# A change to a kernel

A Trainium2 kernel in Tile for eight cores. Each change is traced through the code before it is run; then its result is given, and at the end why.

## The inputs

From the reference program:

~~~python
D_MODEL = 2048
BATCH = 1
SEQ = 512
DEPTH = 1
GRID_W = 64
R_HEADS = 16
R_HEAD_DIM = 64
R_WIDTH = R_HEADS * R_HEAD_DIM
DECAY_LORA = 64
ICLR_LORA = 64
A_Q_HEADS = 16
A_KV_HEADS = 4
A_HEAD_DIM = 64
A_GROUP = A_Q_HEADS // A_KV_HEADS
A_WIDTH = A_Q_HEADS * A_HEAD_DIM
A_KV_WIDTH = A_KV_HEADS * A_HEAD_DIM
AXIS_DIM = A_HEAD_DIM // 2
Q_BLOCK = 128
ROPE_THETA = 10000.0
N_BRANCHES = 2
NORM_EPS = 1e-6
GN_EPS = 64e-5
SHIFT_SIZES = (R_WIDTH, R_WIDTH, R_WIDTH, 2 * DECAY_LORA, 2 * ICLR_LORA)
SHIFT_WIDTH = 3 * R_WIDTH + 2 * DECAY_LORA + 2 * ICLR_LORA
REST_SIZES = (R_WIDTH, A_WIDTH, A_KV_WIDTH, A_KV_WIDTH, A_WIDTH, N_BRANCHES * D_MODEL)
D_IN = SHIFT_WIDTH + 2 * R_WIDTH // 2 * 1 + 2 * A_WIDTH + 2 * A_KV_WIDTH + N_BRANCHES * D_MODEL - R_WIDTH + R_WIDTH // 1 * 0
kernel_name = "hybrid_rwkv7_axial_gqa_gated_block"
_first_inputs = setup_float32
_narrow_inputs = setup_float32
~~~

The reference program's inputs, by name, type and shape, before any split over the cores:

~~~text
x: bfloat16 [1, 512, 2048]
norm_g: bfloat16 [1, 2048]
w_in: bfloat16 [1, 2048, 11008]
shift_mu: bfloat16 [1, 2, 3328]
w0: bfloat16 [1, 2, 1024]
w_up: bfloat16 [1, 2, 64, 1024]
a0: bfloat16 [1, 2, 1024]
a_up: bfloat16 [1, 2, 64, 1024]
k_k: bfloat16 [1, 1024]
k_a: bfloat16 [1, 1024]
r_k: bfloat16 [1, 1024]
gn_w: bfloat16 [1, 1024]
gn_b: bfloat16 [1, 1024]
q_norm_g: bfloat16 [1, 64]
k_norm_g: bfloat16 [1, 64]
w_branch_rwkv: bfloat16 [1, 1024, 2048]
w_branch_attn: bfloat16 [1, 1024, 2048]
w_out: bfloat16 [1, 2048, 2048]
final_norm_g: bfloat16 [2048]
~~~

## The kernel

This version passes the check below.

~~~python
from contextlib import ExitStack, nullcontext
import numpy as np
import ml_dtypes
import concourse.bass as bass
import concourse.tile as tile
from concourse import mybir
from concourse.libnrt import PhysicalAddress
from concourse.masks import make_identity
from concourse.kernels.custom_comms.operand import get_peer_info
from concourse.replica_groups import logical_to_physical_core_id
BF = mybir.dt.bfloat16
F32 = mybir.dt.float32
ACT = mybir.ActivationFunctionType
ALU = mybir.AluOpType
AX = mybir.AxisListType
ALL = ("core_a", "core_b", "hbm")
GROUPS = [list(range(8))]
T, D, KT = 512, 2048, 16
NC4 = 12
KDEC = float(np.exp(-0.5))
def input_shard_spec():
    return {
        "w0": (None, None, ALL),
        "w_up": (None, None, None, ALL),
        "a0": (None, None, ALL),
        "a_up": (None, None, None, ALL),
        "k_k": (None, ALL),
        "k_a": (None, ALL),
        "r_k": (None, ALL),
        "gn_w": (None, ALL),
        "gn_b": (None, ALL),
        "w_branch_rwkv": (None, None, ALL),
        "w_branch_attn": (None, None, ALL),
        "w_out": (None, None, ALL),
        "final_norm_g": (ALL,),
    }
def _constants():
    p = np.arange(128)
    ident = np.eye(128)
    blockones = (p[:, None] // 64 == p[None, :] // 64).astype(np.float64)
    center = ident - blockones / 64.0
    perm = np.zeros((128, 128))
    for i in range(64):
        perm[2 * i + 1, 2 * i] = -1.0
        perm[2 * i, 2 * i + 1] = 1.0
    low = (p[:, None] < 64).astype(np.float64)
    dup = low * (p[:, None] == p[None, :] % 64)
    dperm = np.concatenate([perm[:, 0:64], perm[:, 0:64]], axis=1) * low
    ones64 = low * np.ones((128, 128))
    q = p % 64
    f = np.arange(64)
    masks = []
    for d in range(2):
        before = (q[:, None] < f[None, :]) if d == 0 else (q[:, None] > f[None, :])
        upto = before | (q[:, None] == f[None, :])
        after = (q[:, None] > f[None, :]) if d == 0 else (q[:, None] < f[None, :])
        masks += [-1.0 * before, 1.0 * upto, -1.0 * after]
    eye = (q[:, None] == f[None, :]).astype(np.float64)
    cb = np.concatenate([ident, blockones, center, perm, dup, dperm, ones64] + masks + [eye], axis=1)
    t = np.arange(T)
    freqs = 10000.0 ** (-np.arange(0, 32, 2, dtype=np.float64) / 32.0)
    ang = np.concatenate([(t // 64)[:, None] * freqs, (t % 64)[:, None] * freqs], axis=1)
    pair = q // 2
    cs = np.concatenate([np.cos(ang)[:, pair].T, np.sin(ang)[:, pair].T], axis=1)
    fl = np.ones((8, 66))
    fl[0, 64] = fl[7, 65] = 0.0
    return cb.astype(ml_dtypes.bfloat16), cs.astype(np.float32), fl.astype(np.float32)
def kernel(tc, ins, outs):
    nc = tc.nc
    V, A, G, PE, SP = nc.vector, nc.scalar, nc.gpsimd, nc.tensor, nc.sync
    x, w_in, out = ins["x"], ins["w_in"], outs[0]
    pid = nc.partition_id()
    cb_np, cs_np, fl_np = _constants()
    cb_d = nc.inline_tensor(cb_np, name="cbt")
    cs_d = nc.inline_tensor(cs_np, name="cst")
    fl_d = nc.inline_tensor(fl_np, name="flt")
    stack = ExitStack()
    with stack:
        sb = stack.enter_context(tc.sbuf_pool(name="sb", bufs=1))
        mmp = stack.enter_context(tc.psum_pool(name="mm", bufs=2))
        axp = stack.enter_context(tc.psum_pool(name="aux", bufs=3))
        atp = stack.enter_context(tc.psum_pool(name="atp", bufs=2))
        ptp = stack.enter_context(tc.psum_pool(name="ptp", bufs=1))
        def S(shape, name, dt=BF, tag=None, bufs=None):
            if tag is None:
                return sb.tile(shape, dt, name=name)
            return sb.tile(shape, dt, name=name, tag=tag, bufs=bufs)
        def aux(shape, dt=F32):
            return axp.tile(shape, dt, name="aux", tag="aux")
        def mmt():
            return mmp.tile([128, T], F32, name="mm", tag="mm")
        def att(shape, dt=F32):
            return atp.tile(shape, dt, name="att", tag="att")
        xw = S([66, D], "xw", tag="c4", bufs=NC4)
        flag = S([66, 1], "flag", F32)
        prow_g = S([16, 128], "prow_g")
        prow = S([10, 128], "prow")
        prow2 = S([11, 128], "prow2")
        mu = ins["shift_mu"]
        ident0 = S([128, 128], "ident0")
        make_identity(nc, ident0[:])
        ET = mybir.EngineType
        phase1 = ExitStack()
        phase1.enter_context(tc.manual_schedule(engines={ET.SP, ET.PE, ET.Activation, ET.DVE}))
        def after(bi, other):
            tc.add_manual_dep(bi.ins, getattr(other, "ins", other).name, mybir.DependencyInfo(
                mybir.DependencyClass.Sync, mybir.DependencyReason.DATA), reason="dma order")
        A.preload_act_table_set("natural_log_exp_and_others")
        junk = S([128, 1024], "junk", tag="f2", bufs=8)
        junk2 = S([128, 1024], "junk2", tag="f2", bufs=8)
        gate = [None]
        def loadw(name, parts, eng=SP):
            n = sum(c for _, c in parts)
            t = S([128, KT, n], name, tag="c4", bufs=NC4)
            o = 0
            for col, c in parts:
                bi = eng.dma_start(out=t[:, :, o:o + c],
                                   in_=w_in[0, :, bass.ds(col, c)].rearrange("(k p) c -> p k c", p=128))
                if gate[0] is not None:
                    after(bi, gate[0])
                o += c
            return t
        def load2(name, rows, nk=KT, eng=SP):
            ts = []
            for i in range(nk // 8):
                t = S([128, 8, 256], f"{name}{i}", tag="c4", bufs=NC4)
                bi = eng.dma_start(out=t[:], in_=rows[i * 1024:(i + 1) * 1024].rearrange("(k p) c -> p k c", p=128))
                if gate[0] is not None:
                    after(bi, gate[0])
                ts.append(t)
            return ts
        w_lora = load2("w_lora", w_in[0, 0:1024, 3072:3328], 8)
        SP.dma_start(out=xw[0:64, :], in_=x[0, bass.ds(pid * 64, 64), :])
        SP.dma_start(out=prow_g[:], in_=ins["norm_g"][0, :].rearrange("(a p) -> a p", p=128))
        SP.dma_start(out=flag[:], in_=fl_d[bass.ds(pid, 1), :].rearrange("o p -> p o"))
        A.dma_start(out=xw[64:65, :], in_=x[0, bass.ds((pid * 64 + (T - 1)) % T, 1), :])
        A.dma_start(out=xw[65:66, :], in_=x[0, bass.ds((pid * 64 + 64) % T, 1), :])
        for i in range(2):
            m3 = mu[0, i, 0:3072].rearrange("(j r c) -> j r c", j=3, r=8)
            A.dma_start(out=prow[3 * i:3 * i + 3, :], in_=m3[:, bass.ds(pid, 1), :].rearrange("j r c -> j (r c)"))
            A.dma_start(out=prow[6 + 2 * i:8 + 2 * i, :], in_=mu[0, i, 3072:3328].rearrange("(j c) -> j c", j=2))
        w_lora += load2("w_lorb", w_in[0, 1024:2048, 3072:3328], 8)
        w_k = loadw("w_k", [(pid * 128 + 1024, 128)])
        upw = S([128, 2, 128], "upw")
        G.dma_start(out=prow2[0:2, :], in_=ins["w0"][0])
        G.dma_start(out=prow2[2:4, :], in_=ins["a0"][0])
        for i, nm in enumerate(["k_k", "k_a", "r_k", "gn_w", "gn_b"]):
            G.dma_start(out=prow2[4 + i:5 + i, :], in_=ins[nm][0:1, :])
        for j, nm in enumerate(["q_norm_g", "k_norm_g"]):
            G.dma_start(out=prow2[9 + j:10 + j, :].rearrange("o (e c) -> o e c", e=2),
                        in_=ins[nm][0:1, :].unsqueeze(1).to_broadcast([1, 2, 64]))
        G.dma_start(out=upw[:, 0, :], in_=ins["w_up"][0].rearrange("d r c -> (d r) c"))
        G.dma_start(out=upw[:, 1, :], in_=ins["a_up"][0].rearrange("d r c -> (d r) c"))
        epsx = S([128, 1], "epsx", F32)
        V.memset(epsx[:], 1e-6)
        epsgn = S([128, 1], "epsgn", F32)
        V.memset(epsgn[:], 64e-5)
        ln220 = S([128, 1], "ln220", F32)
        V.memset(ln220[:], float(10.0 * np.log(2.0)))
        gT = S([128, 16], "gT", F32)
        pg = aux([128, 16], BF)
        PE.transpose(pg[:], prow_g[:], ident0[0:16, 0:16])
        V.tensor_copy(gT[:], pg[:])
        ssx = S([66, 2], "ssx", F32)
        rsx = S([66, 1], "rsx", F32)
        dg = S([66, 66], "dg")
        A.activation(junk[0:66, :], xw[:, 0:1024], ACT.Square, accum_out=ssx[:, 0:1])
        V.scalar_tensor_tensor(junk2[0:66, :], xw[:, 1024:2048], 1.0, xw[:, 1024:2048], ALU.mult, ALU.mult, accum_out=ssx[:, 1:2])
        V.tensor_tensor(rsx[:], ssx[:, 0:1], ssx[:, 1:2], ALU.add)
        A.activation(rsx[:], rsx[:], ACT.Ln, scale=1.0 / D, bias=epsx[0:66, :])
        A.activation(rsx[:], rsx[:], ACT.Exp, scale=-0.5)
        V.tensor_scalar(dg[:], ident0[0:66, 0:66], rsx[:], flag[:], ALU.mult, ALU.mult)
        hown = S([128, KT, 64], "hown", tag="f2", bufs=8)
        hedge = S([128, KT, 2], "hedge")
        for g in range(4):
            pt = aux([128, 4, 66])
            for k4 in range(4):
                k = g * 4 + k4
                PE.matmul(pt[:, k4, :], xw[:, k * 128:(k + 1) * 128], dg[:], start=True, stop=True)
            gs = slice(g * 4, g * 4 + 4)
            if g < 3:
                V.tensor_tensor(hown[:, gs, :], pt[:, :, 0:64], gT[:, gs].unsqueeze(2).to_broadcast([128, 4, 64]), ALU.mult)
            else:
                for k4 in range(4):
                    A.activation(hown[:, g * 4 + k4, :], pt[:, k4, 0:64], ACT.Copy, scale=gT[:, g * 4 + k4:g * 4 + k4 + 1])
            V.tensor_tensor(hedge[:, gs, :], pt[:, :, 64:66], gT[:, gs].unsqueeze(2).to_broadcast([128, 4, 2]), ALU.mult)
        NQ = 4
        hq = [S([128, 8, KT // NQ, 64], f"hq{i}") for i in range(NQ)]
        lall = S([128, 8, 128], "lall")
        oa_all = S([128, 8, T], "oa_all")
        or_all = [S([128, 8, 256], f"or_all{i}") for i in range(2)]
        PAT = "R p f -> S p R f"
        cc1 = phase1.enter_context(tc.collective(replica_groups=GROUPS, shared_outs=[t[:] for t in hq + [lall, oa_all] + or_all], sems=NQ + 4))
        for q in range(NQ):
            kq = KT // NQ
            cc1.remote_dma_broadcast_einops(hq[q][:].rearrange("p r k t -> p r (k t)"),
                                            hown[:, q * kq:(q + 1) * kq, :].rearrange("p k t -> p (k t)"),
                                            remote_sem=cc1.sems[q], repeat=PAT)
            cc1.wait_inc(cc1.sems[q], 16, acquire=[hq[q][:]])
        gate[0] = cc1.last_trigger
        w_r = loadw("w_r", [(pid * 128, 128)])
        def proj(ps, w, r0=0, nr=8, c0_=0, cn=128, run=1):
            for k in range(KT):
                wk = w[k // 8][:, k % 8, c0_:c0_ + cn] if isinstance(w, list) else w[:, k, c0_:c0_ + cn]
                with tc.high_priority() if k % run else nullcontext():
                    PE.matmul(ps.rearrange("p (r t) -> p r t", t=64), wk, hq[k // kq][:, r0:r0 + nr, k % kq, :],
                              start=(k == 0), stop=(k == KT - 1))
        ps_l = aux([128, 2, 66])
        for j in range(2):
            for k in range(KT):
                wk = w_lora[k // 8][:, k % 8, 128 * j:128 * j + 128]
                PE.matmul(ps_l[:, j, 1:65], wk, hown[:, k, :], start=(k == 0), stop=(k == KT - 1))
            for k in range(KT):
                wk = w_lora[k // 8][:, k % 8, 128 * j:128 * j + 128]
                PE.matmul(ps_l[:, j, 0:66:65], wk, hedge[:, k, :], start=(k == 0), stop=(k == KT - 1))
        A.preload_act_table_set("exp_and_others")
        par = S([128, 21], "par", F32)
        pp = att([128, 10], BF)
        PE.transpose(pp[:], prow[:], ident0[0:10, 0:10])
        V.tensor_copy(par[:, 0:10], pp[:])
        def pc(i):
            return par[:, i:i + 1]
        c0 = S([128, 5], "c0", F32)
        V.tensor_tensor(c0[:, 3:5], par[:, 6:8], par[:, 8:10], ALU.add)
        V.tensor_scalar(c0[:, 3:5], c0[:, 3:5], -1.0, 1.0, ALU.mult, ALU.add)
        lsh = S([128, 2, 64], "lsh", F32)
        lown = S([128, 2, 64], "lown")
        for j in range(2):
            A.activation(lsh[:, j, :], ps_l[:, j, 1:65], ACT.Copy, scale=c0[:, 3 + j:4 + j])
        for j in range(2):
            V.scalar_tensor_tensor(lsh[:, j, :], ps_l[:, j, 0:64], pc(6 + j), lsh[:, j, :], ALU.mult, ALU.add)
            dst = lsh if j == 0 else lown
            V.scalar_tensor_tensor(dst[:, j, :], ps_l[:, j, 2:66], pc(8 + j), lsh[:, j, :], ALU.mult, ALU.add)
        A.activation(lown[:, 0, :], lsh[:, 0, :], ACT.Tanh)
        V.tensor_tensor(c0[:, 0:3], par[:, 0:3], par[:, 3:6], ALU.add)
        V.tensor_scalar(c0[:, 0:3], c0[:, 0:3], -1.0, 1.0, ALU.mult, ALU.add)
        cc1.remote_dma_broadcast_einops(lall[:], lown[:].rearrange("p j t -> p (j t)"), remote_sem=cc1.sems[NQ], repeat=PAT)
        cc1.wait_inc(cc1.sems[NQ], 16, acquire=[lall[:]])
        gate[0] = cc1.last_trigger
        cb = S([128, cb_np.shape[1]], "cb")
        SP.dma_start(out=cb[:], in_=cb_d[:, :])
        ident, blockones, center, perm = (cb[:, i * 128:(i + 1) * 128] for i in range(4))
        dup, dperm, ones64 = (cb[0:64, i * 128:(i + 1) * 128] for i in range(4, 7))
        m0 = 7 * 128
        maskT = [cb[:, m0 + 192 * d: m0 + 192 * d + 128] for d in range(2)]
        maskN = [cb[:, m0 + 192 * d + 128: m0 + 192 * d + 192] for d in range(2)]
        eye = cb[:, m0 + 384: m0 + 448]
        w_v = loadw("w_v", [(pid * 128 + 2048, 128)])
        smk = S([128, T + 64], "smk")
        G.memset(smk[:], 1.0)
        G.memset(smk[:].rearrange("p (n t) -> p n t", t=64)[:, :, 0:1], 0.0)
        smask = [smk[:, 0:T], smk[:, 1:T + 1]]
        sh = [S([128, T], f"sh{j}", F32, tag="f2", bufs=8) for j in range(3)]
        shb = [S([128, T], f"shb{j}") for j in range(3)]
        rb, kb, vb = shb
        v3 = lambda t: t[:].rearrange("p (n t) -> p n t", t=64)
        def shift(j, ps):
            A.activation(sh[j][:], ps[:], ACT.Copy, scale=c0[:, j:j + 1])
            V.scalar_tensor_tensor(sh[j][:, 1:T], ps[:, 0:T - 1], pc(j), sh[j][:, 1:T], ALU.mult, ALU.add)
            V.scalar_tensor_tensor(shb[j][:, 0:T - 1], ps[:, 1:T], pc(3 + j), sh[j][:, 0:T - 1], ALU.mult, ALU.add)
            V.tensor_copy(shb[j][:, T - 1:T], sh[j][:, T - 1:T])
        lws, thas, cums, E1, e2s, ar, bt, kt_, keff = [], [], [], [], [], [], [], [], []
        ps_k = mmt()
        proj(ps_k[:], w_k)
        pp2 = att([128, 12], BF)
        PE.transpose(pp2[:, 0:11], prow2[:], ident0[0:11, 0:11])
        V.tensor_copy(par[:, 10:21], pp2[:, 0:11])
        half = S([128, 6], "half", F32)
        V.tensor_scalar(half[:, 0:4], par[:, 10:14], 0.5, None, ALU.mult)
        V.tensor_scalar(half[:, 4:5], pc(15), 0.5, None, ALU.mult)
        V.tensor_scalar(half[:, 5:6], pc(15), -0.5, 1.0, ALU.mult, ALU.add)
        qg8 = S([128, 1], "qg8", F32)
        V.tensor_scalar(qg8[:], pc(19), 0.125, None, ALU.mult)
        pws, pas = [], []
        for d in range(2):
            rows = slice(64 * d, 64 * d + 64)
            pw = aux([128, T])
            PE.matmul(pw[:].rearrange("p (r t) -> p r t", r=8), upw[rows, 0, :], lall[rows, :, 0:64], start=True, stop=True)
            pws.append(pw)
        for d in range(2):
            rows = slice(64 * d, 64 * d + 64)
            pa = aux([128, T])
            PE.matmul(pa[:].rearrange("p (r t) -> p r t", r=8), upw[rows, 1, :], lall[rows, :, 64:128], start=True, stop=True)
            pas.append(pa)
        w_q = loadw("w_q", [(pid * 128 + 4352, 128)])
        kvh = pid // 2
        w_kv = loadw("w_kv", [(kvh * 64 + 5376, 64), (kvh * 64 + 5632, 64)])
        cs = S([128, 2 * T], "cs", F32, tag="PTc", bufs=1)
        after(SP.dma_start(out=cs[:], in_=cs_d[:, :]), gate[0])
        cosT, sinT = cs[:, 0:T], cs[:, T:2 * T]
        shift(1, ps_k)
        for d in range(2):
            lw = S([128, T], f"lw{d}", F32, tag="f2", bufs=8)
            A.activation(lw[:], pws[d][:], ACT.Tanh, scale=0.5, bias=half[:, d:d + 1])
            lws.append(lw)
        ksqr = S([128, T], "ksqr", tag="b1", bufs=8)
        A.activation(ksqr[:], kb[:], ACT.Square, scale=pc(14))
        for d in range(2):
            tha = S([128, T], f"tha{d}", tag="b1", bufs=8)
            A.activation(tha[:], pas[d][:], ACT.Tanh, scale=0.5, bias=half[:, 2 + d:3 + d])
            thas.append(tha)
        inv = [S([128, T], f"inv{i}", F32, tag="f2", bufs=8) for i in range(3)]
        pkk = aux([128, T])
        PE.matmul(pkk[:], blockones, ksqr[:], start=True, stop=True)
        ps_r = mmt()
        proj(ps_r[:], w_r)
        for d in range(2):
            V.tensor_scalar(lws[d][:], lws[d][:], -0.5 * KDEC, -0.5 * KDEC, ALU.mult, ALU.add)
            cum = S([128, T], f"cum{d}", F32, tag="f2", bufs=8)
            if d == 0:
                V.tensor_tensor_scan(cum[:], smask[0], lws[d][:], 0.0, ALU.mult, ALU.add)
                V.tensor_scalar(inv[0][:], pkk[:], 1e-24, None, ALU.max)
            else:
                V.tensor_tensor_scan(cum[:, ::-1], smk[:, T:0:-1], lws[d][:, ::-1], 0.0, ALU.mult, ALU.add)
            cums.append(cum)
            e1 = S([128, 8, 65], f"e1{d}")
            G.memset(e1[:, :, 64 * d:64 * d + 1], 1.0)
            E1.append(e1)
            e2s.append(S([128, T], f"e2{d}", tag="b1", bufs=8))
        A.preload_act_table_set("natural_log_exp_and_others")
        A.activation(inv[0][:], inv[0][:], ACT.Ln, scale=float(2.0 ** 20))
        A.activation(inv[0][:], inv[0][:], ACT.Exp, scale=-0.5, bias=ln220[:])
        kkn = S([128, T], "kkn")
        V.scalar_tensor_tensor(kkn[:], kb[:], pc(14), inv[0][:], ALU.mult, ALU.mult)
        for d in range(2):
            o = 1 - d
            A.activation(E1[d][:, :, o:o + 64], v3(cums[d]), ACT.Exp)
            A.activation(e2s[d][:], cums[d][:], ACT.Exp, scale=-1.0)
        for d in range(2):
            o = 1 - d
            tha, e1, e2 = thas[d], E1[d], e2s[d]
            inc, exc = e1[:, :, o:o + 64], e1[:, :, 1 - o:65 - o]
            ar_d = S([128, 2, 8, 64], f"ar{d}")
            sg = S([128, T], f"sg{d}", tag="b1", bufs=8)
            V.tensor_scalar(sg[:], tha[:], 0.5, 0.5, ALU.mult, ALU.add)
            bt_d = S([128, T], f"bt{d}")
            V.tensor_tensor(sg[:], sg[:], kkn[:], ALU.mult)
            V.tensor_tensor(bt_d[:], sg[:], e2[:], ALU.mult)
            V.tensor_tensor(ar_d[:, 0], v3(kkn), exc, ALU.mult)
            if d == 0:
                shift(0, ps_r)
            V.tensor_tensor(ar_d[:, 1], v3(rb), inc, ALU.mult)
            ke = S([128, T], f"ke{d}")
            G.tensor_scalar(ke[:], tha[:], half[:, 4:5], half[:, 5:6], ALU.mult, ALU.add)
            G.tensor_tensor(ke[:], ke[:], kb[:], ALU.mult)
            kt_d = S([128, T], f"kt{d}")
            (V if d == 0 else G).tensor_tensor(kt_d[:], ke[:], e2[:], ALU.mult)
            ar.append(ar_d); bt.append(bt_d); kt_.append(kt_d); keff.append(ke)
        phase1.close()
        w_zr = loadw("w_zr", [(pid * 128 + 3328, 128)])
        w_za = loadw("w_za", [(pid * 128 + 5888, 128)])
        w_ga = load2("w_ga", w_in[0, :, bass.ds(pid * 256 + 8960, 256)])
        w_gr = load2("w_gr", w_in[0, :, bass.ds(pid * 256 + 6912, 256)])
        (wb_a,) = load2("wb_a", ins["w_branch_attn"][0], 8)
        (wb_r,) = load2("wb_r", ins["w_branch_rwkv"][0], 8)
        w_o = load2("w_o", ins["w_out"][0])
        xo = S([128, 4, 256], "xo")
        after(SP.dma_start(out=xo[:], in_=x[0, :, bass.ds(pid * 256, 256)].rearrange("(i p) c -> p i c", p=128)), gate[0])
        gf = S([128, 256], "gf")
        after(SP.dma_start(out=gf[:], in_=ins["final_norm_g"][:].unsqueeze(0).to_broadcast([128, 256])), gate[0])
        vt = S([128, 4, 128], "vt")
        RW = [S([128, 2, 2, 4, 2, 64], f"RW{d}", tag="rw4", bufs=4) for d in range(2)]
        RH = [t[:, 0] for t in RW]
        WUs = [t[:, 1] for t in RW]
        btt = [S([128, 4, 128], f"btt{d}") for d in range(2)]
        ktt = [S([128, 4, 128], f"ktt{d}") for d in range(2)]
        def tr4(srcs):
            p_ = aux([128, 4, 128], BF)
            for b in range(4):
                PE.transpose(p_[:, b, :], srcs(b), ident)
            return p_
        O_loc = S([128, 8, 64], "oloc", F32)
        Rp = [S([128, 8, 64], f"Rp{d}") for d in range(2)]
        PTm = [S([128, 8, 64], f"PTm{d}") for d in range(2)]
        Qh = [S([128, 8, 64], f"Qh{d}", F32) for d in range(2)]
        units = [(h, b, cp) for b in range(4) for cp in range(2) for h in range(2)]
        dunits = [(h, b, cp) for h in range(2) for b in range(4) for cp in range(2)]
        AM, KM, NM, XT = [], [], [], []
        for d in range(2):
            ar_d, bt_d, kt_d = ar[d], bt[d], kt_[d]
            AK = S([128, 2, 2, 4, 2, 64], f"AK{d}", tag="rw4", bufs=4)
            AM_d, KM_d = AK[:, 0], AK[:, 1]
            N_d = S([128, 2, 4, 64], f"N{d}", tag=f"P{d}", bufs=2)
            hs = lambda h: slice(64 * h, 64 * h + 64)
            pBA = [aux([128, 4, 2, 64]) for _ in range(2)]
            for h, b, cp in units:
                n = 2 * b + cp
                PE.matmul(pBA[h][hs(cp), b, :, :], bt_d[hs(h), n * 64:n * 64 + 64], ar_d[hs(h), :, n, :], start=True, stop=True)
            for h in range(2):
                V.tensor_tensor(AM_d[:, h].rearrange("p b s t -> p b (s t)"), pBA[h][:].rearrange("p b s t -> p b (s t)"),
                                maskT[d].unsqueeze(1).to_broadcast([128, 4, 128]), ALU.mult)
            pAB = [aux([128, 4, 64]) for _ in range(2)]
            for h, b, cp in units:
                n = 2 * b + cp
                PE.matmul(pAB[h][hs(cp), b, :], ar_d[hs(h), 0, n, :], bt_d[hs(h), n * 64:n * 64 + 64], start=True, stop=True)
            for h in range(2):
                V.tensor_tensor(N_d[:, h], pAB[h][:], maskN[d].unsqueeze(1).to_broadcast([128, 4, 64]), ALU.mult)
            pKA = [aux([128, 4, 2, 64]) for _ in range(2)]
            for h, b, cp in units:
                n = 2 * b + cp
                PE.matmul(pKA[h][hs(cp), b, :, :], kt_d[hs(h), n * 64:n * 64 + 64], ar_d[hs(h), :, n, :], start=True, stop=True)
            for h in range(2):
                A.copy(KM_d[:, h], pKA[h][:])
                kv_ = KM_d[:, h].rearrange("p b s t -> p b (s t)")
                G.tensor_tensor(kv_, kv_, maskT[d].unsqueeze(1).to_broadcast([128, 4, 128]), ALU.mult)
            AM.append(AM_d); KM.append(KM_d); NM.append(N_d)
            p_ = tr4(lambda b: ar_d[:, 0, 2 * b:2 * b + 2, :].rearrange("p n t -> p (n t)"))
            A.copy(RH[d][:, :, :, 0, :].rearrange("p h b k -> p b h k"), p_[:].rearrange("p b (h k) -> p b h k", h=2))
            p_ = tr4(lambda b: bt_d[:, b * 128:(b + 1) * 128])
            A.copy(btt[d][:], p_[:])
            p_ = tr4(lambda b: kt_d[:, b * 128:(b + 1) * 128])
            A.copy(ktt[d][:], p_[:])
        ps_v = mmt()
        proj(ps_v[:], w_v)
        shift(2, ps_v)
        p_ = tr4(lambda b: vb[:, b * 128:(b + 1) * 128])
        A.copy(vt[:], p_[:])
        hs = lambda h: slice(64 * h, 64 * h + 64)
        cur = []
        for d in range(2):
            X0 = S([128, 2, 4, 64], f"X{d}_0", tag=f"X{d}", bufs=2)
            V.tensor_tensor(X0[:].rearrange("p h b t -> p (h b) t"), AM[d][:, :, :, 0, :].rearrange("p h b t -> p (h b) t"),
                            eye.unsqueeze(1).to_broadcast([128, 8, 64]), ALU.add)
            cur.append((NM[d][:], AM[d][:, :, :, 0, :], X0))
        for j in range(5):
            for d in range(2):
                Pc, PTc, Xc = cur[d]
                pP = aux([128, 2, 4, 64])
                for h, b, cp in dunits:
                    PE.matmul(pP[hs(cp), h, b, :], PTc[hs(cp), h, b, :], Pc[hs(cp), h, b, :], start=True, stop=True)
                Pn = S([128, 2, 4, 64], f"P{d}_{j}", tag=f"P{d}", bufs=2)
                A.copy(Pn[:], pP[:])
                PTn = None
                if j < 4:
                    pPT = aux([128, 2, 4, 64])
                    for h, b, cp in dunits:
                        PE.matmul(pPT[hs(cp), h, b, :], Pc[hs(cp), h, b, :], PTc[hs(cp), h, b, :], start=True, stop=True)
                    PTn_t = S([128, 2, 4, 64], f"PT{d}_{j}", tag=f"PT{d}", bufs=2)
                    (A.copy if d == 0 else V.tensor_copy)(PTn_t[:], pPT[:])
                    PTn = PTn_t[:]
                pX = aux([128, 2, 4, 64])
                for h, b, cp in dunits:
                    PE.matmul(pX[hs(cp), h, b, :], Pn[hs(cp), h, b, :], Xc[hs(cp), h, b, :], start=True, stop=True)
                Xn = S([128, 2, 4, 64], f"X{d}_{j + 1}", tag=f"X{d}", bufs=2)
                V.tensor_tensor(Xn[:], pX[:], Xc[:], ALU.add)
                cur[d] = (Pn[:], PTn, Xn)
        for d in range(2):
            pZ = aux([128, 2, 4, 64])
            for h, b, cp in dunits:
                PE.matmul(pZ[hs(cp), h, b, :], KM[d][hs(cp), h, b, 0, :], vt[hs(cp), b, hs(h)], start=True, stop=True)
            A.copy(RH[d][:, :, :, 1, :], pZ[:])
        Sst = [S([128, 8, 64], f"Sst{d}") for d in range(2)]
        for d in range(2):
            XTd, WU = cur[d][2], WUs[d]
            for h in range(2):
                pW = aux([128, 4, 2, 64])
                for b in range(4):
                    for cp in range(2):
                        PE.matmul(pW[hs(cp), b, :, :], XTd[hs(cp), h, b, :], RH[d][hs(cp), h, b, :, :], start=True, stop=True)
                if h == 0:
                    A.copy(WU[:, h], pW[:])
                else:
                    V.tensor_copy(WU[:, h], pW[:])
        pair = lambda t: t.rearrange("p (b c) t -> p b c t", c=2)
        Dcs = []
        for d in range(2):
            WU = WUs[d]
            pRP = [aux([128, 2, 4, 64]) for _ in range(2)]
            for b in range(4):
                for h in range(2):
                    for cp in range(2):
                        PE.matmul(pRP[cp][hs(h), 0, b, :], WU[hs(cp), h, b, 0, :], AM[d][hs(cp), h, b, 1, :], start=True, stop=True)
                        PE.matmul(pRP[cp][hs(h), 1, b, :], WU[hs(cp), h, b, 0, :], btt[d][hs(cp), b, hs(h)], start=True, stop=True)
            dcol = 64 if d == 0 else 0
            Dcs.append(pair(E1[d][:, :, dcol:dcol + 1]))
            for cp in range(2):
                V.tensor_tensor(pair(PTm[d][:])[:, :, cp, :], eye.unsqueeze(1).to_broadcast([128, 4, 64]), pRP[cp][:, 1], ALU.subtract)
                V.tensor_tensor(pair(Rp[d][:])[:, :, cp, :], pair(ar[d][:, 1])[:, :, cp, :], pRP[cp][:, 0], ALU.subtract)
        orders = [list(range(8)), list(range(7, -1, -1))]
        Ol_v = pair(O_loc[:])
        for d in range(2):
            WU = WUs[d]
            pQO = [aux([128, 2, 4, 64]) for _ in range(2)]
            for b in range(4):
                for h in range(2):
                    for cp in range(2):
                        U0 = WU[hs(cp), h, b, 1, :]
                        vv = vt[hs(cp), b, hs(h)]
                        PE.matmul(pQO[cp][hs(h), 0, b, :], btt[d][hs(cp), b, hs(h)], U0, start=True, stop=False)
                        PE.matmul(pQO[cp][hs(h), 0, b, :], ktt[d][hs(cp), b, hs(h)], vv, start=False, stop=True)
                        PE.matmul(pQO[cp][hs(h), 1, b, :], U0, AM[d][hs(cp), h, b, 1, :], start=True, stop=False)
                        PE.matmul(pQO[cp][hs(h), 1, b, :], vv, KM[d][hs(cp), h, b, 1, :], start=False, stop=True)
            for cp in range(2):
                V.tensor_tensor(pair(Qh[d][:])[:, :, cp, :], pQO[cp][:, 0], Dcs[d][:, :, cp, :].to_broadcast([128, 4, 64]), ALU.mult)
                if d == 0:
                    A.copy(Ol_v[:, :, cp, :], pQO[cp][:, 1])
                else:
                    V.tensor_tensor(Ol_v[:, :, cp, :], pQO[cp][:, 1], Ol_v[:, :, cp, :], ALU.add)
            V.tensor_copy(Sst[d][:, orders[d][1], :], Qh[d][:, orders[d][0], :])
        for i in range(1, 7):
            for d in range(2):
                n, nx = orders[d][i], orders[d][i + 1]
                dcol = 64 if d == 0 else 0
                pS = aux([128, 64])
                for h in range(2):
                    PE.matmul(pS[hs(h), :], PTm[d][hs(h), n, :], Sst[d][hs(h), n, :], start=True, stop=True)
                V.scalar_tensor_tensor(Sst[d][:, nx, :], pS[:], E1[d][:, n, dcol:dcol + 1], Qh[d][:, n, :], ALU.mult, ALU.add)
        kes = S([128, T], "kes", tag="b1", bufs=8)
        G.tensor_tensor(kes[:], keff[0][:], keff[1][:], ALU.add)
        G.tensor_tensor(kes[:], kes[:], rb[:], ALU.mult)
        rkb = S([128, 128], "rkb")
        G.tensor_scalar(rkb[:], blockones, pc(16), None, ALU.mult)
        pcf = aux([128, T])
        PE.matmul(pcf[:], rkb[:], kes[:], start=True, stop=True)
        cvb = S([128, T], "cvb", F32)
        V.tensor_tensor(cvb[:], pcf[:], vb[:], ALU.mult)
        V.tensor_scalar(cvb[:], cvb[:], pc(18), None, ALU.add)
        ps_q = mmt()
        proj(ps_q[:], w_q, run=4)
        qg = S([128, T], "qg", tag="b1", bufs=8)
        qsq = S([128, T], "qsq", tag="b1", bufs=8)
        A.activation(qsq[:], ps_q[:], ACT.Square)
        A.activation(qg[:], ps_q[:], ACT.Copy, scale=qg8[:])
        ps_kv = mmt()
        proj(ps_kv[:], w_kv, run=2)
        kg = S([64, T], "kg", tag="b1", bufs=8)
        ksq = S([64, T], "ksq", tag="b1", bufs=8)
        va = S([128, T], "va")
        A.activation(ksq[:], ps_kv[0:64, :], ACT.Square)
        A.activation(kg[:], ps_kv[0:64, :], ACT.Copy, scale=par[0:64, 20:21])
        V.tensor_copy(va[64:128, :], ps_kv[64:128, :])
        for i, (lhs, sq) in ((1, (blockones, qsq)), (2, (ones64, ksq))):
            p_ = att([128, T])
            PE.matmul(p_[:], lhs, sq[:], start=True, stop=True)
            A.activation(inv[i][:], p_[:], ACT.Ln, scale=1.0 / 64, bias=epsx[:])
            A.activation(inv[i][:], inv[i][:], ACT.Exp, scale=-0.5)
        rot = []
        for i, (lhs1, lhs2, src, nm) in enumerate(((None, perm, qg, "q"), (dup, dperm, kg, "k"))):
            t1 = S([128, T], f"rt1{nm}", F32, tag="f2", bufs=8)
            t2 = S([128, T], f"rt2{nm}", F32, tag="f2", bufs=8)
            ro = S([128, T], f"ro{nm}")
            if lhs1 is None:
                G.tensor_tensor(t1[:], src[:], cosT, ALU.mult)
            else:
                p1 = att([128, T])
                PE.matmul(p1[:], lhs1, src[:], start=True, stop=True)
                V.tensor_tensor(t1[:], p1[:], cosT, ALU.mult)
            p2 = att([128, T])
            PE.matmul(p2[:], lhs2, src[:], start=True, stop=True)
            V.tensor_tensor(t2[:], p2[:], sinT, ALU.mult)
            G.tensor_tensor(t1[:], t1[:], t2[:], ALU.add)
            G.tensor_tensor(ro[:], t1[:], inv[1 + i][:], ALU.mult)
            rot.append(ro)
        qr, kr = rot
        vat = S([128, 4, 64], "vat")
        pv = att([128, 4, 64], BF)
        for c in range(4):
            PE.transpose(pv[:, c, :], va[64:128, c * 128:(c + 1) * 128], ident[64:128, 64:128])
        V.tensor_copy(vat[:], pv[:])
        PT = S([128, 2, 4, T], "PT", tag="PTc", bufs=1)
        def score(i):
            qt, e = i // 2, i % 2
            rows = slice(64 * e, 64 * e + 64)
            psc = att([128, T])
            PE.matmul(psc[:], qr[rows, qt * 128:(qt + 1) * 128], kr[rows, :], start=True, stop=True)
            return psc
        psc_next = score(0)
        for i in range(8):
            qt, e = i // 2, i % 2
            psc = psc_next
            nm = sb.tile([128, 1], F32, name=f"nm{i}")
            V.tensor_reduce(nm[:], psc[:], AX.X, ALU.max, negate=True)
            pe_ = S([128, T], f"pe{i}", tag="pe", bufs=3)
            sm = sb.tile([128, 1], F32, name=f"sm{i}")
            A.activation(pe_[:], psc[:], ACT.Exp, bias=nm[:], accum_out=sm[:])
            if i < 7:
                psc_next = score(i + 1)
            V.reciprocal(sm[:], sm[:])
            V.tensor_scalar(pe_[:], pe_[:], sm[:], None, ALU.mult)
            if e == 0:
                p_ = ptp.tile([128, 2, 4, 128], BF, name="pt", tag="pt")
            for c in range(4):
                PE.transpose(p_[:, e, c, :], pe_[:, c * 128:(c + 1) * 128], ident)
            (A.copy if e else V.tensor_copy)(PT[:, e, :, qt * 128:(qt + 1) * 128], p_[:, e])
        silu = []
        for nm, w in (("r", w_zr), ("a", w_za)):
            ps = mmt()
            proj(ps[:], w, run=4)
            th = S([128, T], "th" + nm, tag="b1", bufs=8)
            z = S([128, T], "z" + nm, tag="b1", bufs=8)
            s_ = S([128, T], "s" + nm)
            last_th = A.activation(th[:], ps[:], ACT.Tanh, scale=0.5)
            V.tensor_scalar(z[:], ps[:], 0.5, None, ALU.mult)
            V.scalar_tensor_tensor(s_[:], th[:], 1.0, z[:], ALU.add, ALU.mult)
            silu.append(s_)
        szr, sza = silu
        after(A.preload_act_table_set("natural_log_exp_and_others"), last_th)
        pO = aux([128, 8, 64])
        for n in range(8):
            for h in range(2):
                ds_ = [d for d in range(2) if not (d == 0 and n == 0) and not (d == 1 and n == 7)]
                for i, d in enumerate(ds_):
                    PE.matmul(pO[hs(h), n, :], Sst[d][hs(h), n, :], Rp[d][hs(h), n, :], start=(i == 0), stop=(i == len(ds_) - 1))
        wkv = S([128, T], "wkv", tag="b1", bufs=8)
        V.tensor_tensor(wkv[:], pO[:].rearrange("p n t -> p (n t)"), O_loc[:].rearrange("p n t -> p (n t)"), ALU.add)
        pcn = aux([128, T])
        PE.matmul(pcn[:], center, wkv[:], start=True, stop=True)
        xsq = S([128, T], "xsq", tag="b1", bufs=8)
        A.activation(xsq[:], pcn[:], ACT.Square)
        pvr = aux([128, T])
        pvr_mm = PE.matmul(pvr[:], blockones, xsq[:], start=True, stop=True)
        grs = S([128, T], "grs", F32, tag="f2", bufs=8)
        A.activation(grs[:], pvr[:], ACT.Ln, scale=1.0 / 64, bias=epsgn[:])
        gn_exp = A.activation(grs[:], grs[:], ACT.Exp, scale=-0.5)
        gnv = S([128, T], "gnv", F32, tag="f2", bufs=8)
        V.tensor_tensor(gnv[:], pcn[:], grs[:], ALU.mult)
        V.scalar_tensor_tensor(gnv[:], gnv[:], pc(17), cvb[:], ALU.mult, ALU.add)
        orr = S([128, T], "orr", tag="b1", bufs=8)
        V.tensor_tensor(orr[:], gnv[:], szr[:], ALU.mult)
        for i in range(2):
            cc1.remote_dma_broadcast_einops(or_all[i][:], orr[:, i * 256:(i + 1) * 256], remote_sem=cc1.sems[NQ + 2 + i], repeat=PAT)
            cc1.wait_inc(cc1.sems[NQ + 2 + i], 16, acquire=[or_all[i][:]])
        po = att([128, T])
        for c in range(4):
            for e in range(2):
                PE.matmul(po[hs(e), :], vat[:, c, :], PT[:, e, c, :], start=(c == 0), stop=(c == 3))
        oa = S([128, T], "oa", tag="b1", bufs=8)
        V.tensor_tensor(oa[:], po[:], sza[:], ALU.mult)
        cc1.remote_dma_broadcast_einops(oa_all[:], oa[:], remote_sem=cc1.sems[NQ + 1], repeat=PAT)
        cc1.wait_inc(cc1.sems[NQ + 1], 16, acquire=[oa_all[:]])
        W2 = 258
        mg_all = [S([128, 8, 256], f"mgall{i}", tag="c4", bufs=NC4) for i in range(4)]
        yall = [S([128, 8, W2], f"yall{i}", tag="rw4", bufs=4) for i in range(4)]
        for t in yall:
            G.memset(t[:], 0.0)
        cc2 = stack.enter_context(tc.collective(replica_groups=GROUPS, shared_outs=[t[:] for t in mg_all + yall], sems=8))
        def gather2(i, dst, src):
            cc2.remote_dma_broadcast_einops(dst, src, remote_sem=cc2.sems[i], repeat=PAT)
            cc2.wait_inc(cc2.sems[i], 16, acquire=[dst])
        def to_root(i, dst, src):
            with tc.high_priority():
                for arm in tc.SwitchCoreId([mybir.EngineType.Pool], n=128):
                    rank = arm.logical % 8
                    chip = [PhysicalAddress.from_phys(logical_to_physical_core_id(arm.logical - rank + r, arm.node_id_4)) for r in range(8)]
                    peers = [get_peer_info(c, chip[0]) for c in chip]
                    me = peers[rank]
                    cc2.remote_dma(dst[:, rank, :], src, remote_sem=cc2.sems[i], pid=me.peer_pid, routing_id=me.peer_routing_id, dma_engine_mask=me.peer_dma_mask)
                    if rank == 0:
                        cc2.wait_inc(cc2.sems[i], sum(bin(p.peer_dma_mask).count("1") for p in peers), acquire=[dst])
        def gates(hf):
            out_ = []
            for nm, w in (("a", w_ga), ("r", w_gr)):
                ps = mmt()
                for m in range(2):
                    proj(ps[:, m * 256:(m + 1) * 256], w, 4 * hf, 4, c0_=m * 128, run=4)
                g_ = S([128, 2, 256], f"g{nm}{hf}")
                A.copy(g_[:], ps[:].rearrange("p (m t) -> p m t", m=2))
                with tc.issue_after(gn_exp.ins):
                    last = A.activation(g_[:], g_[:], ACT.Tanh, scale=0.5)
                V.tensor_scalar(g_[:], g_[:], 0.5, 0.5, ALU.mult, ALU.add)
                out_.append(g_)
            return out_, last
        def branches(hf, ga, gr):
            pa_ = mmt()
            for m in range(2):
                for k in range(8):
                    PE.matmul(pa_[:, m * 256:(m + 1) * 256], wb_a[:, k, m * 128:(m + 1) * 128], oa_all[:, k, hf * 256:(hf + 1) * 256],
                              start=(k == 0), stop=(k == 7))
            ma = S([128, 2, 256], f"ma{hf}")
            V.tensor_tensor(ma[:], pa_[:].rearrange("p (m t) -> p m t", m=2), ga[:], ALU.mult)
            pr_ = mmt()
            for i in range(2):
                for m in range(2):
                    for k in range(8):
                        PE.matmul(pr_[:, i * 256 + m * 128:i * 256 + (m + 1) * 128], wb_r[:, k, m * 128:(m + 1) * 128],
                                  or_all[hf][:, k, i * 128:(i + 1) * 128], start=(k == 0), stop=(k == 7))
                mr = S([128, 2, 128], f"mr{hf}{i}", tag="mr", bufs=2)
                mg = S([128, 2, 128], f"mg{hf}{i}")
                t_ = slice(i * 128, (i + 1) * 128)
                V.tensor_tensor(mr[:], pr_[:, i * 256:(i + 1) * 256].rearrange("p (m t) -> p m t", m=2), gr[:, :, t_], ALU.mult)
                V.tensor_tensor(mg[:], mr[:], ma[:, :, t_], ALU.add)
                gather2(2 * hf + i, mg_all[2 * hf + i][:], mg[:].rearrange("p m t -> p (m t)"))
        def outp(i):
            py = aux([128, 256])
            for k in range(KT):
                PE.matmul(py[:], mg_all[i][:, k // 2, (k % 2) * 128:(k % 2) * 128 + 128], w_o[k // 8][:, k % 8, :], start=(k == 0), stop=(k == KT - 1))
            y = S([128, 256], f"y{i}", F32, tag="f2", bufs=8)
            ys = S([128, 256], f"ys{i}", F32, tag="f2", bufs=8)
            msg = S([128, W2], f"msg{i}")
            V.tensor_tensor(y[:], py[:], xo[:, i, :], ALU.add)
            sy = S([128, 1], f"sy{i}", F32)
            A.activation(ys[:], y[:], ACT.Square, accum_out=sy[:])
            V.tensor_copy(msg[:, 256:257], sy[:])
            V.tensor_tensor(msg[:, 257:258], sy[:], msg[:, 256:257], ALU.subtract)
            V.tensor_tensor(msg[:, 0:256], y[:], gf[:], ALU.mult)
            to_root(4 + i, yall[i][:], msg[:])
        (ga0, gr0), _ = gates(0)
        (ga1, gr1), last_th = gates(1)
        after(A.preload_act_table_set("natural_log_exp_and_others"), last_th)
        branches(0, ga0, gr0)
        branches(1, ga1, gr1)
        def fin(i):
            tok = slice(i * 128, (i + 1) * 128)
            st = S([128, 1], f"st{i}", F32)
            V.tensor_reduce(st[:], yall[i][:, :, 256:258], AX.XY, ALU.add)
            A.activation(st[:], st[:], ACT.Ln, scale=1.0 / D, bias=epsx[:])
            A.activation(st[:], st[:], ACT.Exp, scale=-0.5)
            fo = S([128, 8, 256], f"fo{i}", tag="c4", bufs=NC4)
            V.tensor_scalar(fo[:], yall[i][:, :, 0:256], st[:], None, ALU.mult)
            SP.dma_start(out=out[0, tok, :].rearrange("p (r c) -> p r c", r=8), in_=fo[:])
        with tc.manual_schedule(engines={ET.DVE, ET.Activation, ET.SP, ET.Pool}):
            outp(0)
            outp(1)
            fin(0)
            outp(2)
            fin(1)
            outp(3)
            fin(2)
            fin(3)
~~~

## The check

Each version is built for the chip and then run in the instruction-level simulator with its race detector on. The run must end, and the outputs must be finite and agree with the reference within bounds. A version can fail by a data race, a semaphore race, a deadlock, NaN or inf, wrong values, a read of memory that it has not written, or a refusal by the build. The simulator fills memory that was never written with NaN and refuses most reads of bytes that still belong to an earlier tile. Tile gives a tile its slot at its first write; tiles of one tag take their slots in the order in which the code first writes them, while other ready work may be reordered; a deadlock over slots is found when the kernel is built.

## Change 1, to the kernel above

~~~diff
--- before.py
+++ after.py
@@ -595,6 +595,14 @@
             silu.append(s_)
         szr, sza = silu
         after(A.preload_act_table_set("natural_log_exp_and_others"), last_th)
+        po = att([128, T])
+        for c in range(4):
+            for e in range(2):
+                PE.matmul(po[hs(e), :], vat[:, c, :], PT[:, e, c, :], start=(c == 0), stop=(c == 3))
+        oa = S([128, T], "oa", tag="b1", bufs=8)
+        V.tensor_tensor(oa[:], po[:], sza[:], ALU.mult)
+        cc1.remote_dma_broadcast_einops(oa_all[:], oa[:], remote_sem=cc1.sems[NQ + 1], repeat=PAT)
+        cc1.wait_inc(cc1.sems[NQ + 1], 16, acquire=[oa_all[:]])
         pO = aux([128, 8, 64])
         for n in range(8):
             for h in range(2):
@@ -620,14 +628,6 @@
         for i in range(2):
             cc1.remote_dma_broadcast_einops(or_all[i][:], orr[:, i * 256:(i + 1) * 256], remote_sem=cc1.sems[NQ + 2 + i], repeat=PAT)
             cc1.wait_inc(cc1.sems[NQ + 2 + i], 16, acquire=[or_all[i][:]])
-        po = att([128, T])
-        for c in range(4):
-            for e in range(2):
-                PE.matmul(po[hs(e), :], vat[:, c, :], PT[:, e, c, :], start=(c == 0), stop=(c == 3))
-        oa = S([128, T], "oa", tag="b1", bufs=8)
-        V.tensor_tensor(oa[:], po[:], sza[:], ALU.mult)
-        cc1.remote_dma_broadcast_einops(oa_all[:], oa[:], remote_sem=cc1.sems[NQ + 1], repeat=PAT)
-        cc1.wait_inc(cc1.sems[NQ + 1], 16, acquire=[oa_all[:]])
         W2 = 258
         mg_all = [S([128, 8, 256], f"mgall{i}", tag="c4", bufs=NC4) for i in range(4)]
         yall = [S([128, 8, W2], f"yall{i}", tag="rw4", bufs=4) for i in range(4)]
@@ -660,7 +660,7 @@
                 V.tensor_scalar(g_[:], g_[:], 0.5, 0.5, ALU.mult, ALU.add)
                 out_.append(g_)
             return out_, last
-        def branches(hf, ga, gr):
+        def attn_branch(hf, ga):
             pa_ = mmt()
             for m in range(2):
                 for k in range(8):
@@ -668,6 +668,8 @@
                               start=(k == 0), stop=(k == 7))
             ma = S([128, 2, 256], f"ma{hf}")
             V.tensor_tensor(ma[:], pa_[:].rearrange("p (m t) -> p m t", m=2), ga[:], ALU.mult)
+            return ma
+        def rwkv_branch(hf, ma, gr):
             pr_ = mmt()
             for i in range(2):
                 for m in range(2):
@@ -688,21 +690,19 @@
             ys = S([128, 256], f"ys{i}", F32, tag="f2", bufs=8)
             msg = S([128, W2], f"msg{i}")
             V.tensor_tensor(y[:], py[:], xo[:, i, :], ALU.add)
-            sy = S([128, 1], f"sy{i}", F32)
-            A.activation(ys[:], y[:], ACT.Square, accum_out=sy[:])
-            V.tensor_copy(msg[:, 256:257], sy[:])
-            V.tensor_tensor(msg[:, 257:258], sy[:], msg[:, 256:257], ALU.subtract)
+            A.activation(ys[:], y[:], ACT.Square, accum_out=msg[:, 256:258].bitcast(F32))
             V.tensor_tensor(msg[:, 0:256], y[:], gf[:], ALU.mult)
             to_root(4 + i, yall[i][:], msg[:])
         (ga0, gr0), _ = gates(0)
         (ga1, gr1), last_th = gates(1)
         after(A.preload_act_table_set("natural_log_exp_and_others"), last_th)
-        branches(0, ga0, gr0)
-        branches(1, ga1, gr1)
+        mas = [attn_branch(0, ga0), attn_branch(1, ga1)]
+        rwkv_branch(0, mas[0], gr0)
+        rwkv_branch(1, mas[1], gr1)
         def fin(i):
             tok = slice(i * 128, (i + 1) * 128)
             st = S([128, 1], f"st{i}", F32)
-            V.tensor_reduce(st[:], yall[i][:, :, 256:258], AX.XY, ALU.add)
+            V.tensor_reduce(st[:], yall[i][:, :, 256:258].bitcast(F32), AX.XY, ALU.add)
             A.activation(st[:], st[:], ACT.Ln, scale=1.0 / D, bias=epsx[:])
             A.activation(st[:], st[:], ACT.Exp, scale=-0.5)
             fo = S([128, 8, 256], f"fo{i}", tag="c4", bufs=NC4)
~~~

### Trace

1. The hunks, in order.
- Hunks 1 and 2 move the `po`/`oa` block with its `cc1.sems[NQ + 1]` broadcast and wait from after the `orr` broadcasts to before `pO`. This touches the `att` PSUM pool, tag `b1` and `oa_all`.
- Hunks 3 and 4 split `branches` into `attn_branch`, which returns `ma`, and `rwkv_branch`, which takes `ma`. This touches the `mm` PSUM pool.
- Hunk 5 removes the `sy` tile, `V.tensor_copy(msg[:, 256:257], ...)` and the `msg[:, 257:258]` subtract. `accum_out` now goes to `msg[:, 256:258].bitcast(F32)`. The call order becomes attention 0, attention 1, rwkv 0, rwkv 1.
- Also in hunk 5, the reduce in `fin` reads `yall[i][:, :, 256:258].bitcast(F32)`.

2. Moved reads. Are all operands of the moved `po` block written by then? `vat` is copied from `pv` before the score loop. `PT` gets its four `qt` pieces for both `e` in that loop: trip i=0 writes `PT[:, 0, :, 0:128]`, i=3 writes `PT[:, 1, :, 128:256]`, i=7 writes `PT[:, 1, :, 384:512]`. `sza` comes from `szr, sza = silu`, two lines above the new place. All names exist with those bytes written; closed.

3. Slots of `b1`, 8 buffers. The first writes run `ksqr, tha0, tha1, e20, e21, sg0, sg1, kes, qg, qsq, kg, ksq, thr, zr, tha, za`, and then formerly `wkv, xsq, orr, oa`, now `oa, wkv, xsq, orr`. Can `oa`, the 17th, wait for something that waits for `wkv`? Twelve or fewer earlier tiles are needed to retire, and the readers of all sixteen stand earlier in the code. For instance `kes` ends at `PE.matmul(pcf[:], rkb[:], kes[:]...)`, and `za` at the second `s_`. `oa` itself needs `po` and `sza`, neither of which depends on `wkv`, `xsq` or `orr`. The new order therefore has no backward edge. `oa` holds one slot until its send is over, while `wkv`, `xsq` and `orr` need three more out of eight, and the earlier sixteen have all finished by then. No cycle.

4. PSUM pools in the moved block. `att` has two buffers. Its last users before `po` are the `psc` tiles, whose final readers are the max and Exp of i=7. No `att` tile is created later, so `po` keeps its place in that tag. `aux` order (`pO, pcn, pvr`, then `py`) is unchanged. The two accumulation groups of `po` use `hs(0)` and `hs(1)`, partitions 0–63 and 64–127 of one bank. The Trainium skill's PSUM page clears bits per bank and written quadrant, so `start=True` of e=1 leaves quadrants 0 and 1 alone. Closed.

5. Semaphores of `cc1`. `NQ` is 4 and `sems=NQ + 4` gives indices 0 to 7. Gathers use 0–3, `lall` uses 4, `oa_all` uses 5 and `or_all` uses 6 and 7. Index 5 is now raised before 6 and 7. Could a wait be met by another transfer? Each `wait_inc(..., 16, ...)` has its own index and its own acquired buffer. All cores run the same order, and `oa` needs no remote `or_all` data, so no core waits for a peer that waits for it. `gate[0]` was last set after `lall`, so no load picks up a moved trigger. Closed.

6. The activation-table preload before the moved block: does the block need the old table? It holds only PE matmuls, one Vector multiply and a broadcast. `gn_exp` is still assigned before `gates` uses `gn_exp.ins`. Closed.

7. `mm` pool, two buffers. The order was four gate tiles, `pa_0, pr_0, pa_1, pr_1`, and is now four gate tiles, `pa_0, pa_1, pr_0, pr_1`. Does `pr_0` get a slot? It takes the one freed by `V.tensor_tensor(ma[:], pa_[:]...)` for hf=0, which needs `ga0` and `oa_all`. `pa_1` needs `ga1` and `oa_all`. Neither needs `mg_all` or a `pr_` tile, so neither waits for an rwkv tile. `ma0` and `ma1` have separate names, so holding both is safe. `mas[hf]` matches `gr{hf}` and `or_all[hf]`. `mr` has two buffers and its allocation order over (hf, i) is as before; gather indices `2 * hf + i` run 0, 1, 2, 3. Closed.

8. Legality of the new accumulator output. `msg` is bf16 with W2 = 258, a row of 516 bytes. Columns 256:258 start at byte 512 and span 4 bytes, so the cast gives `[128, 1]` fp32. 512 is a multiple of 4, 516 is 129 words, and SBUF tiles are padded to 32 bytes, so the address meets the element alignment on the Trainium skill's SBUF page. The accumulator adds fp32 results and now lands in fp32, so precision is not reduced. Closed.

9. Receiving view. `yall[i]` is `[128, 8, 258]` bf16, so rank r's pair begins at byte 516·r + 512: 512 for r=0, 2060 for r=3, 4124 for r=7. All are multiples of 4. The cast view is `[128, 8, 1]` fp32 with step 129, and `AX.XY` sums eight values, which matches the eight partial sums of squares. Formerly sixteen bf16 halves (head and remainder) were summed, to the same meaning. `G.memset(t[:], 0.0)` covers the pairs, and zero bits are fp32 zero, so a core that receives nothing still gives Ln of eps. Both producer and consumer changed together; closed.

10. Ordering of `msg`. It now has two writers: ACT for bytes 512–515 and DVE for 0–511. The bytes are disjoint, so the pair is not a race. Does the send wait for both? Its source is `msg[:]`, the whole tile, so the tracked dependency includes the ACT accumulator write as well as the DVE write; semaphores are generated from tile accesses. Before the change DVE was the only writer. In the manual order ACT does Square before the next `fin` work, and that Square depends only on `y`. So Pool's wait on ACT has no path back to the send that waits. On the root, `yall` is read after the arrival wait whose `acquire=[dst]` covers all of it. Closed as far as the printed lines go.

11. Do raw fp32 bits travelling in a bf16 tile cause NaN? The low half of an fp32 number can look like a bf16 NaN. `remote_dma(dst[:, rank, :], src, ...)` has bf16 on both sides, so no cast takes place, and a plain copy is a memory copy on the Trainium skill's DMA page. The only arithmetic reader of those bytes is the fp32 view; `V.tensor_scalar(fo[:], yall[i][:, :, 0:256], ...)` stops at column 255. A check on copied values as bf16 would be the one way to fail, and no line shows such a check.

12. Weighing. The moves add no backward slot edge and no shared semaphore. The riskiest new access is the fp32 pair inside the bf16 message. It closes by the 512-byte offset, the 516-byte step and the matching cast in `fin`. What remains is the possibility that the half patterns or the cast meet an unseen check. The forecast is that the version passes.

Verdict before the run: it passes the check (chance of passing: 82 in 100).

### Result

The version produced NaN or inf.

~~~text
concourse.bass_interp.WorkerFailure: Worker process crashed during simulation: 2 (exit code 1), 5 (exit code 1), 6 (exit code 1), 7 (exit code 1), 8 (exit code 1)
Worker 2 raised bass_rust.NonfiniteError: msg2_2539 has 1 nan elements, 0.0030281007751937986%
(The other workers' errors are in this exception's `raised`, and on stderr.)
~~~

## Trying a fix

Worker 2 reports one NaN element in `msg2_2539`; the texts of workers 5 to 8 are not printed. The share 0.00302810...% is 1/33024, and 128·258 = 33024, so tile `msg2` of `outp(2)` was counted as whole bf16 elements. Change 1's `accum_out=msg[:, 256:258].bitcast(F32)` puts an fp32 sum there. Its low 16 mantissa bits read as bf16 are NaN whenever bits 14 to 7 are all ones and bits 6 to 0 are not zero. Step 11 named such a check and dismissed it. The likely reader is the send of `msg[:]`. The repair can give message and receiver a dtype in which every element is finite. An fp32 carrier does: each word's exponent lies in its upper bf16, which is finite. `yall` and both views in `fin` carry the same slip; restoring the split would undo the change.

~~~diff
--- before.py
+++ after.py
@@ -629,7 +629,7 @@
             cc1.remote_dma_broadcast_einops(or_all[i][:], orr[:, i * 256:(i + 1) * 256], remote_sem=cc1.sems[NQ + 2 + i], repeat=PAT)
             cc1.wait_inc(cc1.sems[NQ + 2 + i], 16, acquire=[or_all[i][:]])
-        W2 = 258
+        W2 = 129
         mg_all = [S([128, 8, 256], f"mgall{i}", tag="c4", bufs=NC4) for i in range(4)]
-        yall = [S([128, 8, W2], f"yall{i}", tag="rw4", bufs=4) for i in range(4)]
+        yall = [S([128, 8, W2], f"yall{i}", F32, tag="rw4", bufs=4) for i in range(4)]
         for t in yall:
             G.memset(t[:], 0.0)
@@ -689,8 +689,8 @@
             y = S([128, 256], f"y{i}", F32, tag="f2", bufs=8)
             ys = S([128, 256], f"ys{i}", F32, tag="f2", bufs=8)
-            msg = S([128, W2], f"msg{i}")
+            msg = S([128, W2], f"msg{i}", F32)
             V.tensor_tensor(y[:], py[:], xo[:, i, :], ALU.add)
-            A.activation(ys[:], y[:], ACT.Square, accum_out=msg[:, 256:258].bitcast(F32))
-            V.tensor_tensor(msg[:, 0:256], y[:], gf[:], ALU.mult)
+            A.activation(ys[:], y[:], ACT.Square, accum_out=msg[:, 128:129])
+            V.tensor_tensor(msg[:, 0:128].bitcast(BF), y[:], gf[:], ALU.mult)
             to_root(4 + i, yall[i][:], msg[:])
         (ga0, gr0), _ = gates(0)
@@ -703,9 +703,9 @@
             tok = slice(i * 128, (i + 1) * 128)
             st = S([128, 1], f"st{i}", F32)
-            V.tensor_reduce(st[:], yall[i][:, :, 256:258].bitcast(F32), AX.XY, ALU.add)
+            V.tensor_reduce(st[:], yall[i][:, :, 128:129], AX.XY, ALU.add)
             A.activation(st[:], st[:], ACT.Ln, scale=1.0 / D, bias=epsx[:])
             A.activation(st[:], st[:], ACT.Exp, scale=-0.5)
             fo = S([128, 8, 256], f"fo{i}", tag="c4", bufs=NC4)
-            V.tensor_scalar(fo[:], yall[i][:, :, 0:256], st[:], None, ALU.mult)
+            V.tensor_scalar(fo[:], yall[i][:, :, 0:128].bitcast(BF), st[:], None, ALU.mult)
             SP.dma_start(out=out[0, tok, :].rearrange("p (r c) -> p r c", r=8), in_=fo[:])
         with tc.manual_schedule(engines={ET.DVE, ET.Activation, ET.SP, ET.Pool}):
~~~

The send now reads 129 fp32 words: 128 hold pairs of finite bf16 values, and the last holds the finite sum, so none is NaN or inf as fp32. Rows remain 516 bytes and `yall` 4128 bytes per partition, so slots, offsets and send counts are unchanged. The new risk is the narrowing `bitcast(BF)` on two slices, one strided by 129 words; only widening has been built before. A pass is expected. Chance of passing: 86 in 100.

The patched version passed the check.

The pass confirms that fp32 carriers for `msg` and `yall`, with narrowing casts on two slices, satisfy the check; the patched version was not run on a chip. The same bytes travel as before, so the patch only quiets the check, and no overlap is given up. The cause errs twice: "both views in `fin`" never read a half sum as bf16, and restoring the split undoes only that part, not "the change".

## Why change 1 failed

The deciding rule is read from the message and borne out by the patch: finiteness is judged under the dtype in which the bytes are accessed, here the bf16 of `msg[:]`, and not only in arithmetic or in the outputs. The passing kernel kept within it because `sy` was written there as a bf16 head and a bf16 remainder, both finite.

On a chip only the checker objects: the Trainium skill's DMA page gives a memory copy as the default operation, both sides share a dtype, and `fin` reads the pair only as fp32.

The trace in hindsight. Step 11 asked the right question and then closed it wrongly with "no line shows such a check". It assumed that finiteness is judged only in arithmetic or outputs. The check's list fails a version for NaN or inf without limiting that to arithmetic, and `msg = S([128, W2], f"msg{i}")` takes the default `dt=BF` of `S`, the type under which the whole of `msg[:]` is sent.

A count would have shown the risk: 128 sums per tile, four tiles and eight cores give 4,096 largely arbitrary lower halves. At about 1 in 256, some sixteen should look nonfinite, so a clean run was improbable. The patched version removes that chance, since no access reads a sum's lower half as a bf16 element.

Step 12 repeated the doubt as an unseen check and still forecast a pass. Step 3 also lists the first writes out of order: the code writes `qsq` before `qg` and `ksq` before `kg`. This did not affect the result.

To carry over. When raw fp32 bits are packed into a bf16 tile, find each access that takes them as bf16, a send of the whole tile included, check whether a half-word can look like a bf16 NaN or inf there, and count how many such halves a run makes.
